# A change to a kernel

A Trainium2 kernel in raw Bass for eight cores. Each change is traced through the code before it is run; then its result is given, and at the end why.

## The inputs

From the reference program:

~~~python
D_MODEL = 1024
BATCH = 8
SEQ = 2048
DEPTH = 1
DA_HEADS = 4
DA_HEAD_DIM = 64
DA_V_DIM = 2 * DA_HEAD_DIM
RET_HEADS = 4
RET_QK_DIM = 64
RET_V_DIM = 128
RET_CHUNK = 128
Q_BLOCK = 128
D_FF = 2816
ROPE_THETA = 10000.0
EPS = 1e-6
N_MOD = 9
DA_QK_W = DA_HEADS * 2 * DA_HEAD_DIM
DA_V_W = DA_HEADS * DA_V_DIM
RET_QK_W = RET_HEADS * RET_QK_DIM
RET_V_W = RET_HEADS * RET_V_DIM
IN_SPLITS = (DA_QK_W, DA_QK_W, DA_V_W, RET_QK_W, RET_QK_W, RET_V_W, RET_V_W, D_MODEL, D_MODEL)
IN_WIDTH = 2 * DA_QK_W + DA_V_W + 2 * RET_QK_W + 2 * RET_V_W + 2 * D_MODEL
def setup_inputs(seed: int = 0) -> dict:
    key = jax.random.key(seed)
    ks = jax.random.split(key, 32)
    f32 = jnp.float32
    L = DEPTH
    D = D_MODEL
    def nrm(k, shape, scale):
        return jax.random.normal(k, shape, f32) * scale
    def gain(k, shape):
        return 1.0 + 0.05 * jax.random.normal(k, shape, f32)
    base_logit = jnp.log(2.0 ** (5.0 + jnp.arange(RET_HEADS, dtype=f32)) - 1.0)
    offset = jax.random.randint(ks[2], (BATCH, 1), 0, 1024, dtype=jnp.int32)
    positions = jnp.arange(SEQ, dtype=jnp.int32)[None, :] + offset
    return {
        'x': nrm(ks[0], (BATCH, SEQ, D), 1.0),
        'c': nrm(ks[1], (BATCH, D), 1.0),
        'positions': positions,
        'w_ada': nrm(ks[3], (L, D, N_MOD * D), D ** -0.5),
        'b_ada': nrm(ks[4], (L, N_MOD * D), 0.02),
        'norm_ffn1': gain(ks[5], (L, D)),
        'ffn1_w1': nrm(ks[6], (L, D, D_FF), D ** -0.5),
        'ffn1_w3': nrm(ks[7], (L, D, D_FF), D ** -0.5),
        'ffn1_w2': nrm(ks[8], (L, D_FF, D), D_FF ** -0.5),
        'norm_mix': gain(ks[9], (L, D)),
        'w_in': nrm(ks[10], (L, D, IN_WIDTH), D ** -0.5),
        'b_merge': nrm(ks[11], (L, 2, D), 0.02),
        'da_q_gain': gain(ks[12], (L, DA_HEAD_DIM)),
        'da_k_gain': gain(ks[13], (L, DA_HEAD_DIM)),
        'da_lambda_q1': nrm(ks[14], (L, DA_HEAD_DIM), 0.1),
        'da_lambda_k1': nrm(ks[15], (L, DA_HEAD_DIM), 0.1),
        'da_lambda_q2': nrm(ks[16], (L, DA_HEAD_DIM), 0.1),
        'da_lambda_k2': nrm(ks[17], (L, DA_HEAD_DIM), 0.1),
        'da_subln': gain(ks[18], (L, DA_V_DIM)),
        'ret_decay_f': base_logit[None] + nrm(ks[19], (L, RET_HEADS), 0.1),
        'ret_decay_b': base_logit[None] + nrm(ks[20], (L, RET_HEADS), 0.1),
        'ret_norm': gain(ks[21], (L, RET_V_DIM)),
        'w_branch_a': nrm(ks[22], (L, DA_V_W, D), DA_V_W ** -0.5),
        'w_branch_r': nrm(ks[23], (L, RET_V_W, D), RET_V_W ** -0.5),
        'w_out': nrm(ks[24], (L, D, D), D ** -0.5),
        'norm_ffn2': gain(ks[25], (L, D)),
        'ffn2_w1': nrm(ks[26], (L, D, D_FF), D ** -0.5),
        'ffn2_w3': nrm(ks[27], (L, D, D_FF), D ** -0.5),
        'ffn2_w2': nrm(ks[28], (L, D_FF, D), D_FF ** -0.5),
    }
~~~

## The kernel

This version passes the check below. Parts that the changes do not touch are left out, as marked.

~~~python
import math
import numpy as np
import concourse.bass as bass
import concourse.mybir as mybir
from concourse.bass_utils import run_bass_kernel_spmd
F32 = mybir.dt.float32
BF16 = mybir.dt.bfloat16
I32 = mybir.dt.int32
AF = mybir.ActivationFunctionType
ALU = mybir.AluOpType
AX = mybir.AxisListType
D = 1024
S = 2048
NB = 8
DFF = 2816
NCH = D // 128
# ... lines 17 to 28 left out
        self.sem = nc.alloc_semaphore(name)
# ... lines 30 to 32 left out
    def up(self, key=None, by=1):
        self.n += by
        self.now[key] = self.n
        return by
    def at(self, key):
        return 1 if self.known is None else self.known[key]
def write_program(nc, table):
    sigs = {}
    def sig(name):
        sigs[name] = Sig(nc, name, table)
        return sigs[name]
# ... lines 44 to 50 left out
    bada_d = din("b_adaT", [128, 72])
    gains_d = din("gainsT", [128, 3 * NCH])
# ... lines 53 to 57 left out
    ones_d = din("ones", [128, 128])
    blk_d = din("blk", [128, 128]); rmat_d = din("rmat", [128, 128])
    inv_d = din("inv", [128, 2])
    etab_d = din("etab", [128, 128]); diag2_d = din("diag2", [128, 128]); xe_d = din("xe", [128, 256])
    jv_d = din("jv", [128, 2])
    gqk_d = din("gqk", [128, 2]); lqk_d = din("lqk", [128, 256])
    gsub_d = din("gsubT", [128, 1]); gret_d = din("gretT", [128, 1])
    dec_d = din("dec", [128, 12]); bm_d = din("bmT", [128, 16])
    wba_d = din("w_ba", [NCH * 128, 512]); wbr_d = din("w_br", [NCH * 128, 512])
    wout_d = din("w_out", [4 * 128, 2048])
    arena = nc.alloc_sbuf_tensor('arena', [128, 207 * 256], F32)
    pp = [nc.alloc_psum_tensor('pp%d' % i, [128, 1024], F32) for i in range(4)]
    def view(off, dtype, shape, parts=128):
        n = math.prod(shape)
        es = DSIZE[dtype]
        assert off % 4 == 0 and off + n * es <= 207 * 1024, (off, shape)
        ap = arena.bitcast(dtype)[0:parts, off // es: off // es + n]
        if len(shape) == 2:
            ap = ap.rearrange("p (a b) -> p a b", a=shape[0])
        elif len(shape) == 3:
            ap = ap.rearrange("p (a b c) -> p a b c", a=shape[0], b=shape[1])
        elif len(shape) == 4:
            ap = ap.rearrange("p (a b c d) -> p a b c d", a=shape[0], b=shape[1], c=shape[2])
        return ap
    def ps(i, a=0, b=512):
        return pp[i // 2][:, (i % 2) * 512 + a:(i % 2) * 512 + b]
    def ps_bf4(i):
        base = (i % 2) * 1024
        return pp[i // 2].bitcast(BF16)[:, base:base + 512]
    def chunk(n):
        return slice(n * 128, (n + 1) * 128)
    K = 1024
    OFF_CONST = 64 * K
    OFF_FREE = 70 * K
    XT = view(0, F32, [NCH, S])
    at = [OFF_CONST]
    def const(dtype, shape):
        v = view(at[0], dtype, shape)
        at[0] += math.prod(shape) * DSIZE[dtype]
        return v
    ONESF = const(F32, [128]); IDB = const(BF16, [128])
    MOD = const(F32, [72]); BADA = const(F32, [72]); GAINS = const(F32, [24])
    CT = const(F32, [NCH]); SC = const(F32, [NCH])
    NA = const(F32, [24]); HG = const(F32, [24]); EPSC = const(F32, [1])
    BLKF = const(F32, [128]); RMB = const(BF16, [128]); INV = const(F32, [2])
    GQK = const(F32, [2]); GSUB = const(F32, [1]); GRC = const(F32, [1]); DEC = const(F32, [12])
    BM = const(F32, [16]); LGN = const(F32, [12]); LG = const(F32, [12])
    ET = const(F32, [128]); DG = const(F32, [128]); XE = const(F32, [2, 128]); JV = const(F32, [2])
    GAM = const(F32, [4]); ZET = const(F32, [8])
    NLAM = const(F32, [1]); LTMP = const(F32, [8])
    SSR = const(F32, [2, 4]); RSR = const(F32, [2, 4])
    assert at[0] <= OFF_FREE
# ... lines 110 to 115 stand in the diff
    HTG = view(OFF_FREE, BF16, [NCH, 1024])
    GT = view(OFF_FREE + 16 * K, BF16, [NFC, 1024])
    W1s = [view(OFF_FREE + 60 * K + i * 8 * K, BF16, [NCH, 256]) for i in range(3)]
    W3s = [view(OFF_FREE + 60 * K + i * 8 * K + 4 * K, BF16, [NCH, 256]) for i in range(3)]
    W2s = [view(OFF_FREE + 84 * K + i * 11 * K, BF16, [NFC, 256]) for i in range(2)]
    O_SCR = OFF_FREE + 106 * K
    SL = [view(O_SCR + i * 2 * K, F32, [512]) for i in range(2)]
    FSQ = [view(O_SCR + 4 * K + i * 2 * K, F32, [512]) for i in range(2)]
    FRS = [view(O_SCR + 8 * K + i * 2 * K, F32, [512]) for i in range(2)]
    FTM = [view(O_SCR + 12 * K + i * 2 * K, F32, [512]) for i in range(2)]
    FSQM = [view(OFF_FREE + 132 * K + i * 2 * K, F32, [512]) for i in range(2)]
    FSTM = view(OFF_FREE + 106 * K, F32, [512])
    FTMM = [view(OFF_FREE + 110 * K + i * 2 * K, F32, [512]) for i in range(2)]
    LQK = view(OFF_FREE + 134 * K, F32, [256]); PRD = view(OFF_FREE + 135 * K, F32, [128])
    POSI = view(OFF_FREE + 126 * K, I32, [512]); POSF = view(OFF_FREE + 122 * K, F32, [512])
    KI = view(OFF_FREE + 126 * K, I32, [512]); WM = view(OFF_FREE + 126 * K, F32, [512])
    KF = view(OFF_FREE + 128 * K, F32, [512])
    COSC = [view(OFF_FREE + o * K, F32, [512]) for o in (124, 120)]
    SINC = [view(OFF_FREE + o * K, F32, [512]) for o in (130, 108)]
    HTH = [view(OFF_FREE + i * 16 * K, BF16, [NCH, 1024]) for i in range(2)]
    KT = view(OFF_FREE + 32 * K, BF16, [2, S])
    VA = view(OFF_FREE + 40 * K, BF16, [NT, 2, 130])
    PT = view(OFF_FREE + 48 * K + 512, BF16, [3, 2, 512])
    WS = [view(OFF_FREE + o * K, BF16, [NCH, 256]) for o in (76, 80, 56)]
    COS = view(OFF_FREE + 60 * K, F32, [S]); SIN = view(OFF_FREE + 68 * K, F32, [S])
    OAT = view(OFF_FREE + 84 * K, BF16, [4, S])
    QT = view(OFF_FREE + 100 * K, BF16, [2, S])
    ZSb = [view(OFF_FREE + (122 + i * 2) * K, F32, [512]) for i in range(2)]
    ZRb = [view(OFF_FREE + (126 + i * 2) * K, F32, [512]) for i in range(2)]
    ZCb = [view(OFF_FREE + (130 + i * 2) * K, F32, [512]) for i in range(2)]
    ZNb = view(OFF_FREE + 134 * K, BF16, [2, 512])
    ZDb = [view(OFF_FREE + (49 + i * 2) * K, F32, [512]) for i in range(2)]
    O_EP = OFF_FREE + 110 * K
    ACS = view(O_EP, F32, [8, 129])
    T1e = view(O_EP + 4 * K + 256, F32, [4, 128]); Oe = view(O_EP + 6 * K + 256, F32, [4, 128])
    ONe = view(O_EP + 8 * K + 256, BF16, [4, 128])
    RC = view(O_EP + 9 * K + 256, F32, [4, 2]); RL = view(O_EP + 9 * K + 288, F32, [4])
    RSE = view(O_EP + 9 * K + 320, F32, [4])
    RQT = view(OFF_FREE + 100 * K, BF16, [2, S]); RKT = view(OFF_FREE + 108 * K, BF16, [2, S])
    YT = view(OFF_FREE + 100 * K, BF16, [4, S])
    VR = view(OFF_FREE + 32 * K, BF16, [NT, 512]); SG = view(OFF_FREE + 116 * K, BF16, [NT, 512])
    RB = view(OFF_FREE + 60 * K, BF16, [NT, 4, 128])
    MK = view(OFF_FREE + 48 * K, F32, [2, 2, 128]); XI = view(OFF_FREE + 50 * K, F32, [2, 2, 128])
    ST = [view(OFF_FREE + (52 + 2 * i) * K, F32, [4, 128]) for i in range(2)]
    JR = view(OFF_FREE + 52 * K, F32, [4, 128]); YG = view(OFF_FREE + 54 * K, BF16, [2, 4, 128])
    KZ = view(OFF_FREE + 132 * K, BF16, [2, 8, 64]); PR = view(OFF_FREE + 132 * K, BF16, [2, 2, 256])
    QX = [view(OFF_FREE + (56 + 2 * i) * K, BF16, [2, 2, 2, 128]) for i in range(2)]
    MG = [view(OFF_FREE + o * K, BF16, [S]) for o in (32, 36, 40, 44, 48, 124, 128, 132)]
    O_MW = [OFF_FREE + o * K for o in (76, 60)]
    MWA = [view(o, BF16, [NCH, 128]) for o in O_MW]
    MWR = [view(o + 2 * K, BF16, [NCH, 128]) for o in O_MW]
    MBA = [view(o + 4 * K, BF16, [4, 128]) for o in O_MW]
    MBR = [view(o + 5 * K, BF16, [4, 128]) for o in O_MW]
    SA = [view(OFF_FREE + (116 + i * 2) * K, F32, [512]) for i in range(2)]
    SR = [view(OFF_FREE + (120 + i * 2) * K, F32, [512]) for i in range(2)]
    WO = [view(OFF_FREE + o * K, BF16, [NCH, 256]) for o in (52, 56, 66, 70)]
    def ht(k, g):
        return HTH[g // 2][:, k, (g % 2) * 512:(g % 2 + 1) * 512]
    def ht_tile(k, tt):
        return HTH[tt // 8][:, k, (tt % 8) * 128:(tt % 8 + 1) * 128]
    CTL = sig('c_loaded')
    CON, CONB, CON2 = sig('const_loaded'), sig('constb_loaded'), sig('const2_loaded')
    WAL = [[sig('wada_loaded%d_%d' % (g, k)) for k in range(NCH)] for g in range(2)]
    WSTL = [sig('wada_staged%d' % i) for i in range(2)]
    XL = [[sig('x_loaded%d_%d' % (h, c)) for c in range(NCH)] for h in range(2)]
    W13L = [sig('w13_loaded%d' % i) for i in range(3)]
    W2L = [sig('w2_loaded%d' % i) for i in range(2)]
    POL, TBL = sig('pos_loaded'), sig('tables_spread')
    WSL = [sig('win_loaded%d' % i) for i in range(3)]
    MWL = [sig('mw_loaded%d' % i) for i in range(2)]
    WOL = [sig('wout_loaded%d' % i) for i in range(4)]
    OST = sig('out_stored')
    SIC, ADA, EPC, MODS = sig('silu_c'), sig('ada_mm'), sig('eps_set'), sig('mod_step')
    ADV = sig('ada_scaled')
    FAD = sig('ffn_norm_add')
    NSQ, NSS = sig('norm_square'), sig('norm_sum')
    NLN, NRS, NMU, HTD = sig('norm_ln'), sig('norm_rs'), sig('norm_mult'), sig('norm_ht')
    NMUP, HTV = sig('norm_mult_pool'), sig('norm_ht_dve')
    UPA, UPB, SIL, GLU, DWN, RES = (sig('up_a'), sig('up_b'), sig('silu'), sig('glu'), sig('down'), sig('residual'))
    LAMD, LAMA, ROD, ROA = sig('lam_dve'), sig('lam_act'), sig('rope_dve'), sig('rope_act')
    ZMM, ZSQ, ZSS, ZLN, ZRS, ZQN, ZCP = (sig('z_mm'), sig('z_square'), sig('z_sum'), sig('z_ln'), sig('z_rs'),
                                        sig('z_normed'), sig('z_copied'))
    ZRO, ZT1, ZT2, ZQK = sig('z_rot'), sig('z_cos'), sig('z_sin'), sig('z_done')
    ZT1P = sig('z_cos_pool')
    MSD = sig('qz_va_set')
    VMM, VCA, VCD, GCA = sig('v_mm'), sig('v_copied_act'), sig('v_copied_dve'), sig('gate_silu')
    SMM, EXP, PVM = sig('score_mm'), sig('exp'), sig('pv_mm')
    ACD, EPD, EPA = sig('acc_copied'), sig('epi_dve'), sig('epi_act')
    OTP, OCD = sig('o_transposed'), sig('o_copied')
    RSD, RSA = sig('ret_setup_dve'), sig('ret_setup_act')
    RTK, RKZ, RKV, RSC, RRB = (sig('ret_kt'), sig('ret_kz'), sig('ret_kv'), sig('ret_state'), sig('ret_state_bf'))
    RSM, RMK, RQX, RPV = sig('ret_score'), sig('ret_masked'), sig('ret_qx'), sig('ret_pv')
    RQZ = sig('ret_qx_zero')
    RSQ, RRD, RLN, RRS = sig('ret_square'), sig('ret_reduce'), sig('ret_ln'), sig('ret_rs')
    RYG, RTR, RYT = sig('ret_gated'), sig('ret_transposed'), sig('ret_done')
    MGA, MGB, MGC, MGD = sig('mg_a'), sig('mg_b'), sig('mg_ga'), sig('mg_gr')
    MSA, MSR, MM1, MM2, MMG = sig('mg_sa'), sig('mg_sr'), sig('mg_m1'), sig('mg_m2'), sig('merged')
    WOM = sig('wout_mm')
    def block_of(w_d, i, shape):
        return w_d[i * 128:(i + 1) * 128, :].rearrange("p (c n) -> p c n", c=shape)
    def win_block(c0, w):
        return win_d[c0 * D:(c0 + w) * D].rearrange("(p c n) -> p c n", p=128, c=NCH)
    x_v = x_d.rearrange("(c p) s -> p c s", p=128)
    o_v = out_d.rearrange("(c p) s -> p c s", p=128)
    w1_d, w3_d, w2_d = (f1w1_d, f2w1_d), (f1w3_d, f2w3_d), (f1w2_d, f2w2_d)
    def tok(g):
# ... lines 222 to 230 stand in the diff
                    WAL[g][k].sem, WAL[g][k].up('in', 16))
        for dst, src in ((BLKF, blk_d), (INV, inv_d), (GQK, gqk_d), (GSUB, gsub_d), (GRC, gret_d),
                         (DEC, dec_d), (BM, bm_d), (ET, etab_d), (DG, diag2_d), (JV, jv_d),
                         (LQK, lqk_d)):
            sp.dma_start(out=dst, in_=src).then_inc(CON2.sem, CON2.up('all', 16))
        sp.dma_start(out=XE, in_=xe_d.rearrange("p (a b) -> p a b", a=2)).then_inc(CON2.sem, CON2.up('all', 16))
        for c in range(NCH):
            sp.dma_start(out=XT[:, c, 1024:2048], in_=x_v[:, c, 1024:2048]).then_inc(XL[1][c].sem, XL[1][c].up('in', 16))
    def sp_ada(sp):
        for i in range(2 * NCH, 9 * NCH):
            g, k = i // NCH, i % NCH
            if i >= 2 * NCH + 2:
                sp.wait_ge(ADV.sem, ADV.at(((i - 2) // NCH, (i - 2) % NCH)))
            elif i == 2 * NCH:
                sp.wait_ge(HTD.sem, HTD.at(((0, 0), NCH - 2)))
                sp.wait_ge(HTV.sem, HTV.at(((0, 0), NCH - 1)))
            sp.dma_start(out=ADS[i % 2], in_=wada_d[i * 128:(i + 1) * 128, :]).then_inc(
                WSTL[i % 2].sem, WSTL[i % 2].up((g, k), 16))
    def act_x_loads(act):
        for c in range(NCH):
            act.dma_start(out=XT[:, c, 0:1024], in_=x_v[:, c, 0:1024]).then_inc(XL[0][c].sem, XL[0][c].up('in', 16))
    def pool_prologue(pool):
        pool.dma_start(out=IDB, in_=ident_d).then_inc(CONB.sem, CONB.up('all', 16))
        pool.dma_start(out=RMB, in_=rmat_d).then_inc(CONB.sem, CONB.up('all', 16))
# ... lines 255 to 303 stand in the diff
            for g in range(2):
                x_ready(act, 0, g, c)
                if c >= 2:
                    act.wait_ge(NSS.sem, NSS.at(((0, g), NCH - 1 - (c - 2))))
                act.activation(out=SQ0[c % 2 * 2 + g], in_=XT[:, c, tok(g)], func=AF.Square).then_inc(
                    NSQ.sem, NSQ.up(((0, g), c)))
        for g in range(2):
            act_rs(act, 0, g)
# ... lines 312 to 334 stand in the diff
    def dve_mod(dve, g):
        n, what = g // 3, g % 3
        cols = slice(g * 8, (g + 1) * 8)
        if g == 0:
            dve.wait_ge(CON.sem, CON.at('all'))
        dve.wait_ge(ADA.sem, ADA.at(g))
        dve.tensor_tensor(out=MOD[:, cols], in0=ada_ps(g), in1=BADA[:, cols], op=ALU.add).then_inc(
            MODS.sem, MODS.up(('mod', g)))
        if what == 1:
            dve.wait_ge(MODS.sem, MODS.at(('mod', g)))
            dve.scalar_tensor_tensor(out=NA[:, n * 8:(n + 1) * 8], in0=MOD[:, cols], scalar=1.0,
                                     in1=GAINS[:, n * 8:(n + 1) * 8], op0=ALU.add, op1=ALU.mult).then_inc(
                MODS.sem, MODS.up(('na', n)))
        if what == 2:
            dve.wait_ge(MODS.sem, MODS.at(('mod', g)))
            dve.tensor_scalar(out=HG[:, n * 8:(n + 1) * 8], in0=MOD[:, cols], scalar1=(1.0 if n == 1 else 0.5),
                              scalar2=None, op0=ALU.mult).then_inc(MODS.sem, MODS.up(('hg', n)))
    ADA_PLACES = ([(0, 'u', i) for i in range(5, 2 * NFC, 2)] + [(0, 'd', i) for i in range(2 * NCH)]
                  + [(1, 'u', i) for i in range(0, 2 * NFC - 4, 2)])
    assert len(ADA_PLACES) == 7 * NCH
    ADA_TERM = {place: (2 + i // NCH, i % NCH) for i, place in enumerate(ADA_PLACES)}
    ADA_SUM = {(tg, kind, i + 2): g for (tg, kind, i), (g, k) in ADA_TERM.items() if k == NCH - 1}
    def dve_ada(dve, place):
        if place in ADA_SUM:
            dve_mod(dve, ADA_SUM[place])
        if place in ADA_TERM:
            dve_ada_term(dve, *ADA_TERM[place])
    def x_ready(eng, n, g, c):
        if n == 0:
            eng.wait_ge(XL[g // 2][c].sem, XL[g // 2][c].at('in'))
        else:
            eng.wait_ge(RES.sem, RES.at((n - 1, c, g)))
    def late(n, g):
        return n == 1 and g >= 2
    def early(n, g):
        return n == 2 and g < 2
    def fsq(n, g):
        return FSQM[g % 2] if late(n, g) else FSQ[g % 2]
    def ftm(n, g, c):
        return FTMM[c % 2] if late(n, g) else (FTM[0], FSQ[0])[c % 2] if n == 1 else FTM[c % 2]
    def fst(n, g, c):
        return FSTM if late(n, g) else FTM[g % 2] if early(n, g) else FTM[c % 2]
    def sum_bank(n, g):
        return (7, 5)[g % 2] if late(n, g) else 6 + g if early(n, g) else 4 if n == 0 and g == 1 else 6
    def act_square(act, n, g, c):
        x_ready(act, n, g, c)
        if c:
            if late(n, g):
                pg, pc = (2, c) if g == 3 else (3, c - 1)
                if pc:
                    act.wait_ge(FAD.sem, FAD.at((n, pg, pc)))
            elif early(n, g):
                if c >= 2:
                    act.wait_ge(FAD.sem, FAD.at((n, g, c - 1)))
            elif c >= 3:
                act.wait_ge(FAD.sem, FAD.at((n, g, c - 2)))
            elif g % 2:
                act.wait_ge(FAD.sem, FAD.at((n, g - 1, NCH - 1)))
            elif n == 1:
                act.wait_ge(HTD.sem, HTD.at(((0, 3), NCH - 1)))
        dst = fsq(n, g) if c == 0 else fst(n, g, c)
        act.activation(out=dst, in_=XT[:, c, tok(g)], func=AF.Square).then_inc(NSQ.sem, NSQ.up(((n, g), c)))
    def dve_square_add(dve, n, g, c):
        dve.wait_ge(NSQ.sem, NSQ.at(((n, g), c)))
        if c >= 2:
            dve.wait_ge(FAD.sem, FAD.at((n, g, c - 1)))
        dve.tensor_tensor(out=fsq(n, g), in0=fsq(n, g), in1=fst(n, g, c), op=ALU.add).then_inc(
            FAD.sem, FAD.up((n, g, c)))
    def pe_square_sum(pe, n, g):
        pe.wait_ge(FAD.sem, FAD.at((n, g, NCH - 1)))
        if n == 1 and g == 0:
            pe.wait_ge(NLN.sem, NLN.at(((0, 3), 0)))
        elif g % 2 and not late(n, g) and not early(n, g):
            pe.wait_ge(NLN.sem, NLN.at(((n, g - 1), 0)))
        pe.matmul(ps(sum_bank(n, g)), lhsT=ONESF, rhs=fsq(n, g), start=True, stop=True).then_inc(
            NSS.sem, NSS.up(((n, g), 0)))
# ... lines 411 to 417 stand in the diff
        act.activation(out=FRS[g % 2], in_=FRS[g % 2], func=AF.Exp, scale=-0.5).then_inc(
            NRS.sem, NRS.up(((n, g), 0)))
    def dve_normed(dve, n, g, c):
        i = (g % 2) * NCH + c
        if c == 0:
            dve.wait_ge(NRS.sem, NRS.at(((n, g), 0)))
            if not late(n, g):
                dve.wait_ge(FAD.sem, FAD.at((n, g | 1, NCH - 1)))
        if i >= 2:
            pg, pc = (g, c - 2) if c >= 2 else (g - 1, NCH - 2 + c)
            dve.wait_ge(HTD.sem, HTD.at(((n, pg), pc)))
        dve.tensor_tensor(out=ftm(n, g, c), in0=XT[:, c, tok(g)], in1=FRS[g % 2], op=ALU.mult).then_inc(
            NMU.sem, NMU.up(((n, g), c)))
    def pool_normed(pool, n, g, c):
        if c == 1:
            pool.wait_ge(NRS.sem, NRS.at(((n, g), 0)))
        if c >= 3 or g % 2:
            pg, pc = (g, c - 2) if c >= 2 else (g - 1, NCH - 2 + c)
            pool.wait_ge(HTD.sem, HTD.at(((n, pg), pc)))
        pool.tensor_tensor(out=ftm(n, g, c), in0=XT[:, c, tok(g)], in1=FRS[g % 2], op=ALU.mult).then_inc(
            NMUP.sem, NMUP.up(((n, g), c)))
    def act_modulate(act, n, g, c):
        if late(n, g) and c % 2:
            act.wait_ge(NMUP.sem, NMUP.at(((n, g), c)))
        else:
            act.wait_ge(NMU.sem, NMU.at(((n, g), c)))
        dst = ht(c, g) if n == 1 else HTG[:, c, (g % 2) * 512:(g % 2 + 1) * 512]
        act.activation(out=dst, in_=ftm(n, g, c), func=AF.Identity,
                       scale=NA[:, n * 8 + c:n * 8 + c + 1],
                       bias=MOD[:, 3 * n * 8 + c:3 * n * 8 + c + 1]).then_inc(HTD.sem, HTD.up(((n, g), c)))
    def pool_ffn(pool, n):
        i = n // 2
        for tg in range(2):
            for j in range(11):
                sl = (j + n) % 3
                if j >= 3:
                    pool.wait_ge(UPB.sem, UPB.at((n, tg, (j - 3) * 2 + 1, 1)))
                elif tg:
                    pool.wait_ge(UPB.sem, UPB.at((n, 0, (9 + j if j < 2 else 8) * 2 + 1, 1)))
                elif n:
                    if j == 0:
# ... lines 459 to 466 stand in the diff
            for j in range(4):
                sl = j % 2
                if j >= 2:
                    pool.wait_ge(DWN.sem, DWN.at((n, tg, (j - 2) * 2 + 1, 1)))
                elif tg:
                    pool.wait_ge(DWN.sem, DWN.at((n, 0, (j + 2) * 2 + 1, 1)))
                elif n == 0:
                    pool.wait_ge(ADA.sem, ADA.at(1))
                for a, b in ((0, 6), (6, 11), (11, 17), (17, 22)):
                    pool.dma_start(out=W2s[sl][:, a:b, :], in_=block_of(w2_d[i], j, NFC)[:, a:b, :]).then_inc(
                        W2L[sl].sem, W2L[sl].up((n, tg, j), 16))
    def pe_ffn(pe, n):
        if n == 0:
            pe_prologue(pe)
        for tg in range(2):
            for m in range(2 * NFC):
                f, half, q = m // 2, m % 2, m % 2
                j, fl = f // 2, f % 2
                sl = (j + n) % 3
                if n == 0 and (tg, 'u', m) in ADA_SUM:
                    pe_ada(pe, ADA_SUM[(tg, 'u', m)])
                if fl == 0 and half == 0:
                    pe.wait_ge(W13L[sl].sem, W13L[sl].at((n, tg, j)))
                if m >= 2:
                    pe.wait_ge(GLU.sem, GLU.at((n, tg, f - 1, half)))
                elif tg:
                    pe.wait_ge(GLU.sem, GLU.at((n, 0, NFC - 1, half)))
                elif n and m == 0:
                    pe.wait_ge(RES.sem, RES.at((1, NCH - 1, 2)))
                for k in range(NCH):
                    if m < 2:
                        ht_made = HTV if n == 0 and tg == 0 and k % 2 else HTD
                        pe.wait_ge(ht_made.sem, ht_made.at(((n, tg * 2 + half), k)))
                    mm = pe.matmul(ps(2 * q), lhsT=W1s[sl][:, k, fl * 128:(fl + 1) * 128],
                                   rhs=HTG[:, k, half * 512:(half + 1) * 512], start=(k == 0), stop=(k == NCH - 1))
                mm.then_inc(UPA.sem, UPA.up((n, tg, f, half)))
                if n and tg == 0 and m == 0:
                    pe.wait_ge(RES.sem, RES.at((1, NCH - 1, 3)))
                for k in range(NCH):
                    mm = pe.matmul(ps(2 * q + 1), lhsT=W3s[sl][:, k, fl * 128:(fl + 1) * 128],
                                   rhs=HTG[:, k, half * 512:(half + 1) * 512], start=(k == 0), stop=(k == NCH - 1))
                mm.then_inc(UPB.sem, UPB.up((n, tg, f, half)))
            if tg == 0:
                pe_square_sum(pe, n, 2)
            elif n == 0:
                pe_square_sum(pe, 1, 0)
            for d in range(NCH):
                j, dl = d // 2, d % 2
                if dl == 0:
# ... lines 516 to 518 left out
                for half in range(2):
                    if n == 0 and (tg, 'd', 2 * d + half) in ADA_SUM:
                        pe_ada(pe, ADA_SUM[(tg, 'd', 2 * d + half)])
# ... lines 522 to 527 left out
                    for f in range(NFC):
                        mm = pe.matmul(ps(4 + half), lhsT=W2s[j % 2][:, f, dl * 128:(dl + 1) * 128],
                                       rhs=GT[:, f, half * 512:(half + 1) * 512], start=(f == 0), stop=(f == NFC - 1))
                    mm.then_inc(DWN.sem, DWN.up((n, tg, d, half)))
                    if n == 0 and tg and d == 0 and half == 0:
                        pe_square_sum(pe, 1, 1)
    def act_ffn(act, n):
        if n == 0:
            act_first_norm(act)
        for tg in range(2):
            for m in range(2 * NFC):
# ... lines 539 to 542 left out
                elif tg:
# ... lines 544 to 557 left out
            elif n == 0:
# ... lines 559 to 569 left out
    def dve_ffn(dve, n):
        if n == 0:
            dve_first_norm(dve)
        for tg in range(2):
            for m in range(2 * NFC):
# ... lines 575 to 577 left out
                if n == 0 and tg == 0 and m == 0:
                    dve.wait_ge(ADA.sem, ADA.at(1))
# ... lines 580 to 591 left out
            for d in range(NCH):
                for half in range(2):
                    g = tg * 2 + half
                    dve.wait_ge(DWN.sem, DWN.at((n, tg, d, half)))
                    dve.scalar_tensor_tensor(out=XT[:, d, tok(g)], in0=ps(4 + half),
                                             scalar=HG[:, n * 8 + d:n * 8 + d + 1], in1=XT[:, d, tok(g)],
# ... lines 598 to 609 left out
            elif n == 0:
# ... lines 611 to 619 left out
    def dve_lam_sums(dve):
        dve.wait_ge(CON2.sem, CON2.at('all'))
# ... lines 622 to 640 left out
    def act_lam(act):
        act.wait_ge(CON2.sem, CON2.at('all'))
# ... lines 643 to 647 left out
    def sp_pos(sp):
        sp.wait_ge(ADV.sem, ADV.at((8, NCH - 1)))
        sp.dma_start(out=POSI, in_=pos_d).then_inc(POL.sem, POL.up('in', 16))
    def sp_tables(sp, br):
        if br == 0:
            sp.wait_ge(UPB.sem, UPB.at((0, 1, NFC - 1, 1)))
        else:
            sp.wait_ge(ZQK.sem, ZQK.at((('k', 1), 1, 3)))
        for key, dst, src in (('sin', SIN, SINC[br]), ('cos', COS, COSC[br])):
            sp.wait_ge(ROA.sem, ROA.at((br, key)))
            for b in range(4):
                for q in range(4):
                    sp.dma_start(out=dst[q * 32:(q + 1) * 32, tok(b)], in_=src[b * 32:(b + 1) * 32, :]).then_inc(
                        TBL.sem, TBL.up(br, 16))
    def dve_tables(dve, br, part):
# ... lines 663 to 678 left out
        dst, shift, w = ((SINC[br], 0.0, 's'), (COSC[br], math.pi / 2, 'c'))[part - 1]
        step(dve.tensor_scalar(out=dst, in0=ang, scalar1=shift, scalar2=None, op0=ALU.add), w + 'a')
        step(dve.tensor_scalar(out=KF, in0=dst, scalar1=PI_LO, scalar2=None, op0=ALU.is_gt), w + 'g')
        step(dve.tensor_scalar(out=WM, in0=dst, scalar1=-PI_LO, scalar2=None, op0=ALU.is_lt), w + 'l')
        step(dve.scalar_tensor_tensor(out=dst, in0=KF, scalar=-TWO_PI, in1=dst, op0=ALU.mult, op1=ALU.add), w + 'p')
        step(dve.scalar_tensor_tensor(out=dst, in0=WM, scalar=TWO_PI, in1=dst, op0=ALU.mult, op1=ALU.add), w + 'm')
        step(dve.tensor_scalar(out=dst, in0=dst, scalar1=PI_LO, scalar2=-PI_LO, op0=ALU.min, op1=ALU.max), w + 'x')
# ... lines 686 to 690 left out
    LOADS = [('q', 0), ('k', 0), ('v', 0), ('q', 1), ('k', 1), ('v', 1),
# ... lines 692 to 700 left out
    def pool_win(pool, load):
# ... lines 702 to 705 left out
        if i >= 3:
            mm, key = last_mm(LOADS[i - 3])
            pool.wait_ge(mm.sem, mm.at(key))
        elif i < 2:
# ... lines 710 to 716 left out
    ZBANK = (0, 1, 6)
    def pe_qk_product(pe, us, pr, i):
# ... lines 719 to 726 left out
        elif pr and i == 2:
            pe.wait_ge(ACD.sem, ACD.at((0, 1, 3, 2)))
        for k in range(NCH):
            mm = pe.matmul(ps(ZBANK[i % 3]), lhsT=WS[sl][:, k, hl * 128:(hl + 1) * 128], rhs=ht(k, g),
                           start=(k == 0), stop=(k == NCH - 1))
        mm.then_inc(ZMM.sem, ZMM.up(us[i]))
    def pe_qk(pe, pr):
        us = pair_units(pr)
        if pr == 0:
            pe.wait_ge(CON2.sem, CON2.at('all'))
            pe.wait_ge(CONB.sem, CONB.at('all'))
# ... lines 738 to 779 left out
    def dve_qk(dve, pr):
# ... lines 781 to 783 left out
        for i in range(len(us) + 1):
# ... lines 785 to 791 left out
            if i >= 1:
# ... lines 793 to 795 left out
                dve.tensor_tensor(out=ZDb[b], in0=ps(4 + b), in1=SIN[:, tok(g)], op=ALU.mult).then_inc(
# ... lines 797 to 799 left out
                dst = QT if load[0] == 'q' else KT
                dve.tensor_tensor(out=dst[:, hl, tok(g)], in0=ZCb[b], in1=ZDb[b], op=ALU.add).then_inc(
                    ZQK.sem, ZQK.up(u))
    def pool_qk(pool, pr):
        for i, u in enumerate(pair_units(pr)):
# ... lines 805 to 809 left out
            pool.tensor_tensor(out=ZCb[i % 2], in0=ZNb[:, i % 2, :], in1=COS[:, tok(u[2])], op=ALU.mult).then_inc(
                ZT1P.sem, ZT1P.up(u))
    RET_UNITS = [((z, pr), 0, g) for pr in range(2) for z in ('rq', 'rk') for g in range(4)]
    def pe_rqk(pe):
        us = RET_UNITS
        for i in range(len(us) + 1):
            if i < len(us):
# ... lines 817 to 822 left out
                for k in range(NCH):
                    mm = pe.matmul(ps(i % 3), lhsT=WS[sl][:, k, 0:128], rhs=ht(k, g), start=(k == 0),
                                   stop=(k == NCH - 1))
                mm.then_inc(ZMM.sem, ZMM.up(us[i]))
            if i == 3:
                pe_da_out(pe, 1, 1, 3)
            if i >= 1:
# ... lines 830 to 832 left out
                elif i == 2:
# ... lines 834 to 845 left out
    def pool_rqk(pool):
        pool.wait_ge(TBL.sem, TBL.at(1))
        for i, u in enumerate(RET_UNITS):
            pool.wait_ge(ZCP.sem, ZCP.at(u))
            pool.tensor_tensor(out=ZCb[i % 2], in0=ZNb[:, i % 2, :], in1=COS[:, tok(u[2])], op=ALU.mult).then_inc(
# ... lines 851 to 853 left out
    def dve_rqk(dve):
        dve.wait_ge(TBL.sem, TBL.at(1))
        for i, u in enumerate(RET_UNITS):
            load, _, g = u
            dve.wait_ge(ZRO.sem, ZRO.at(u))
            dve.tensor_tensor(out=ZSb[i % 2], in0=ps(3 + i % 2), in1=SIN[:, tok(g)], op=ALU.mult).then_inc(
# ... lines 860 to 862 left out
            dst = RQT if load[0] == 'rq' else RKT
            dve.tensor_tensor(out=dst[:, load[1], tok(g)], in0=ZCb[i % 2], in1=ZSb[i % 2], op=ALU.add).then_inc(
# ... lines 865 to 876 left out
    def pe_tokens(pe, load, tiles=range(NT)):
        sl = SLOT[load]
        for tt in tiles:
# ... lines 880 to 885 left out
            elif load == ('rg', 1):
                pe.wait_ge(GCA.sem, GCA.at((('rg', 0), NT - 2 + b)))
            elif load == ('rg', 0) or load == ('rv', 1):
                cp = VCA if b == 0 else VCD
                pe.wait_ge(cp.sem, cp.at((('rv', 1 if load[0] == 'rg' else 0), NT - 2 + b)))
            elif load != ('v', 0):
                pe.wait_ge(OCD.sem, OCD.at((0 if load == ('v', 1) else 1, 1, 3)))
            for k in range(NCH):
                mm = pe.matmul(ps(6 + b, 0, 256), lhsT=ht_tile(k, tt), rhs=WS[sl][:, k, 0:256],
                               start=(k == 0), stop=(k == NCH - 1))
            mm.then_inc(VMM.sem, VMM.up((load, tt)))
# ... lines 897 to 906 left out
    def v_src(load, b):
        src = ps(6 + b, 0, 256)
        return src.rearrange("p (h d) -> p h d", h=2) if load[0] == 'v' else src
    DA_STEPS = [(hl, qg, kt) for hl in range(2) for qg in range(4) for kt in range(NT)]
    DA_RS, DA_OUT = 9, 11
    def pe_da_scores(pe, pr, i):
# ... lines 913 to 915 left out
        elif i == 0:
            pe.wait_ge(ZQK.sem, ZQK.at((('k', pr), 1, 3)))
        for m in range(2):
            rows = slice(m * 64, (m + 1) * 64)
            mm = pe.matmul(ps(2 * (i % 2) + m), lhsT=KT[rows, hl, chunk(kt)], rhs=QT[rows, hl, tok(qg)],
                           start=True, stop=True)
        mm.then_inc(SMM.sem, SMM.up((pr, hl, qg, kt)))
    def pe_da_pv(pe, pr, i):
# ... lines 924 to 929 left out
        for j in range(8):
# ... lines 931 to 934 left out
            mm = pe.matmul(ps(4 + j // 3, c, c + 129), lhsT=PT[:, i % 3, m, chunk(qt)], rhs=VA[:, kt, hl, 0:129],
                           start=(kt == 0 and j % 3 == 0), stop=(kt == NT - 1), skip_group_check=True)
        mm.then_inc(PVM.sem, PVM.up((pr, hl, qg, kt)))
# ... lines 938 to 967 left out
    def dve_da(dve, pr):
        for hl in range(2):
            for qg in range(4):
# ... lines 971 to 981 left out
                acc = ACS.rearrange("p (t m) c -> p t m c", m=2)
                step(dve.reciprocal(out=RC, in_=acc[:, :, :, 128]), 'rc')
                step(dve.tensor_scalar(out=RL, in0=RC[:, :, 1], scalar1=NLAM[:, 0:1], scalar2=None, op0=ALU.mult), 'rl')
                dve.tensor_tensor(out=T1e, in0=acc[:, :, 1, 0:128], in1=RL.unsqueeze(2).to_broadcast([128, 4, 128]),
                                  op=ALU.mult).then_inc(EPD.sem, EPD.up(u + ('t1',)))
                step(dve.tensor_tensor(out=Oe, in0=acc[:, :, 0, 0:128], in1=RC[:, :, 0:1].to_broadcast([128, 4, 128]),
# ... lines 988 to 995 left out
                dve.tensor_scalar(out=OAT[:, pr * 2 + hl, tok(qg)], in0=ps_bf4(7), scalar1=GSUB[:, 0:1], scalar2=None,
# ... lines 997 to 1036 left out
    def pe_rt_kv(pe, sl):
# ... lines 1038 to 1043 left out
        for di, n in enumerate((sl, NT - 1 - sl)):
            for pr in range(2):
                for hh in range(2):
                    c, h = (di * 2 + pr) * 128, pr * 2 + hh
                    mm = pe.matmul(ps(2 + sl % 2, c, c + 128)[hh * 64:(hh + 1) * 64, :],
                                   lhsT=KZ[:, sl % 2, di * 4 + h, :], rhs=VR[:, n, h * 128:(h + 1) * 128],
                                   start=True, stop=True)
        mm.then_inc(RKV.sem, RKV.up(sl))
# ... lines 1052 to 1079 left out
    def pe_rt_scores(pe, n):
        if n >= 2:
            pe.wait_ge(RMK.sem, RMK.at(n - 2))
        elif n == 1:
            pe.wait_ge(RSC.sem, RSC.at(NSL - 1))
        for h in range(4):
            pr, rows = h // 2, slice((h % 2) * 64, (h % 2 + 1) * 64)
            mm = pe.matmul(ps(2 * (n % 2) + h % 2, pr * 128, (pr + 1) * 128), lhsT=RKT[rows, pr, chunk(n)],
                           rhs=RQT[rows, pr, chunk(n)], start=True, stop=True)
        mm.then_inc(RSM.sem, RSM.up(n))
    def rt_y(n):
        return 4 + n % 3
    def pe_rt_pv(pe, n):
# ... lines 1093 to 1100 left out
        for h in range(4):
            pr, hh = h // 2, h % 2
            out = ps(rt_y(n), h * 128, (h + 1) * 128)
            mm = pe.matmul(out, lhsT=PR[:, n % 2, hh, pr * 128:(pr + 1) * 128], rhs=VR[:, n, h * 128:(h + 1) * 128], start=(h == 0), stop=False,
                           skip_group_check=True)
            for di in range(2):
                if n != di * (NT - 1):
                    mm = pe.matmul(out, lhsT=QX[n % 2][:, hh, pr, di, :], rhs=RB[:, n, di * 2 + pr, :], start=False,
                                   stop=(di == 1 or n == NT - 1), skip_group_check=True)
        mm.then_inc(RPV.sem, RPV.up(n))
# ... lines 1111 to 1211 left out
    def pool_merge(pool, d):
# ... lines 1213 to 1215 left out
        elif d == 0:
# ... lines 1217 to 1219 left out
        for dst, src in ((MWA[sl], win_block(3072 + d * 128, 128)), (MWR[sl], win_block(4096 + d * 128, 128)),
                         (MBA[sl], block_of(wba_d, d, 4)), (MBR[sl], block_of(wbr_d, d, 4))):
            pool.dma_start(out=dst, in_=src).then_inc(MWL[sl].sem, MWL[sl].up(d, 16))
# ... lines 1223 to 1229 left out
    def pe_merge(pe):
        for d in range(NCH):
            sl = d % 2
            pe.wait_ge(MWL[sl].sem, MWL[sl].at(d))
            for tq in range(4):
# ... lines 1235 to 1239 left out
                elif b == 1:
# ... lines 1241 to 1244 left out
                for c in range(4):
                    mm = pe.matmul(ps(b * 4), lhsT=MBA[sl][:, c, :], rhs=OAT[:, c, tok(tq)], start=(c == 0),
                                   stop=(c == 3))
                mm.then_inc(MGA.sem, MGA.up((d, tq)))
                for c in range(4):
                    mm = pe.matmul(ps(b * 4 + 1), lhsT=MBR[sl][:, c, :], rhs=YT[:, c, tok(tq)], start=(c == 0),
                                   stop=(c == 3))
                mm.then_inc(MGB.sem, MGB.up((d, tq)))
                for k in range(NCH):
                    mm = pe.matmul(ps(b * 4 + 2), lhsT=MWA[sl][:, k, :], rhs=ht(k, tq), start=(k == 0),
                                   stop=(k == NCH - 1))
                mm.then_inc(MGC.sem, MGC.up((d, tq)))
                for k in range(NCH):
                    mm = pe.matmul(ps(b * 4 + 3), lhsT=MWR[sl][:, k, :], rhs=ht(k, tq), start=(k == 0),
                                   stop=(k == NCH - 1))
                mm.then_inc(MGD.sem, MGD.up((d, tq)))
    OUT_STEPS = [(d, 2 * th + tl) for th in range(2) for d in range(NCH) for tl in range(2)]
    def pe_out(pe):
        for s, (d, tq) in enumerate(OUT_STEPS):
# ... lines 1264 to 1272 left out
            for k in range(NCH):
                mm = pe.matmul(ps(s % 2), lhsT=WO[j][:, k, dl * 128:(dl + 1) * 128], rhs=MG[k][:, tok(tq)],
                               start=(k == 0), stop=(k == NCH - 1))
            mm.then_inc(WOM.sem, WOM.up((d, tq)))
# ... lines 1277 to 1287 left out
    def dve_out(dve):
        dve.wait_ge(MODS.sem, MODS.at(('hg', 1)))
        for s, (d, tq) in enumerate(OUT_STEPS):
            dve.wait_ge(WOM.sem, WOM.at((d, tq)))
            dve.scalar_tensor_tensor(out=XT[:, d, tok(tq)], in0=ps(s % 2), scalar=HG[:, 8 + d:9 + d],
                                     in1=XT[:, d, tok(tq)], op0=ALU.mult, op1=ALU.add).then_inc(
# ... lines 1294 to 1313 left out
    def dve_merge(dve):
        for d in range(NCH):
            for tq in range(4):
# ... lines 1317 to 1327 left out
                dve.tensor_tensor(out=MG[d][:, tok(tq)], in0=SA[b], in1=SR[b], op=ALU.add).then_inc(
                    MMG.sem, MMG.up((d, tq)))
    def sp_out(sp):
        for tg in range(2):
            for d in range(NCH):
                sp.wait_ge(RES.sem, RES.at((2, d, tg * 2 + 1)))
                sp.dma_start(out=o_v[:, d, tg * 1024:(tg + 1) * 1024],
                             in_=XT[:, d, tg * 1024:(tg + 1) * 1024]).then_inc(OST.sem, OST.up((tg, d), 16))
        sp.wait_ge(OST.sem, OST.at((1, NCH - 1)))
    with nc.Block() as block:
# ... lines 1338 to 1408 left out
        def _(sp):
            sp_prologue(sp)
            sp_ada(sp)
            sp_pos(sp)
            sp_tables(sp, 0)
            sp_tables(sp, 1)
            sp_out(sp)
# ... lines 1416 to 1422 left out
def _consts():
    return {
        "ident": np.eye(128, dtype=np.float32),
        "ones": np.ones((128, 128), dtype=np.float32),
        "blk": np.kron(np.eye(2, dtype=np.float32), np.ones((64, 64), dtype=np.float32)),
# ... lines 1428 to 1434 left out
def _rmat():
    r = np.zeros((128, 128), dtype=np.float32)
    for m in range(128):
        src = (m // 64) * 64 + ((m % 64) + 32) % 64
        r[src, m] = -1.0 if m % 64 < 32 else 1.0
# ... lines 1440 to 1502 left out
~~~

## The check

Each version is built for the chip and then run in the instruction-level simulator with its race detector on. The run must end, and the outputs must be finite and agree with the reference within bounds. A version can fail by a data race, a semaphore race, a deadlock, NaN or inf, wrong values, a read of memory that it has not written, or a refusal by the build. The simulator fills memory that was never written with NaN and refuses most reads of bytes that still belong to an earlier tile. The race detector takes semaphore waits and drains, with what follows from them, as order. Queue order serves between TensorE's matmuls and transposes, except in the row-tile case below; on another engine it does not order a compute instruction's write after an earlier compute instruction's read, whatever the distance. It also counts as data races, when nothing orders them, two engines on one PSUM bank and 32-partition quadrant, reads included; two matmuls from different row tiles of one tiling mode into one bank and quadrant; and two Pool instructions in which different Q7 cores both read or both write the same 16 partitions, the cores being counted from each operand's start partition. A wait on an engine's compute instruction covers its earlier compute instructions. Most reads of SBUF or PSUM bytes last written under another tensor's name are refused, padding included.

## Change 1, to the kernel above

~~~diff
--- before.py
+++ after.py
@@ -110,6 +110,7 @@
     ADP = [view(OFF_FREE + 16 * K + i * 4 * K, F32, [1024]) for i in range(11)]
     ADP += [view(OFF_FREE + 84 * K + i * 4 * K, F32, [1024]) for i in range(5)]
     ACCA = view(OFF_FREE + 122 * K, F32, [1024])
+    ACCF = [view(OFF_FREE + (76 + i * 4) * K, F32, [1024]) for i in range(2)]
     SQ0 = [view(OFF_FREE + (106 + i * 2) * K, F32, [512]) for i in range(4)]
     NM0 = [[view(OFF_FREE + (o + c * 2) * K, F32, [512]) for c in range(NCH)] for o in (118, 16)]
     ADS = [view(OFF_FREE + 126 * K + i * 4 * K, F32, [1024]) for i in range(2)]
@@ -222,9 +223,11 @@
         return slice(g * 512, (g + 1) * 512)
     def sp_prologue(sp):
         sp.dma_start(out=CT, in_=cT_d).then_inc(CTL.sem, CTL.up('in', 16))
-        for dst, src in ((ONESF, ones_d), (BADA, bada_d), (GAINS, gains_d)):
-            sp.dma_start(out=dst, in_=src).then_inc(CON.sem, CON.up('all', 16))
+        sp.dma_start(out=ONESF, in_=ones_d).then_inc(CON.sem, CON.up('ones', 16))
         for g in range(2):
+            if g:
+                for dst, src in ((BADA, bada_d), (GAINS, gains_d)):
+                    sp.dma_start(out=dst, in_=src).then_inc(CON.sem, CON.up('all', 16))
             for k in range(NCH):
                 i = g * NCH + k
                 sp.dma_start(out=ADP[i], in_=wada_d[i * 128:(i + 1) * 128, :]).then_inc(
@@ -255,49 +258,48 @@
     def act_prologue(act):
         act.wait_ge(CTL.sem, CTL.at('in'))
         act.activation(out=SC, in_=CT, func=AF.Silu).then_inc(SIC.sem, SIC.up('silu'))
+    def acc_of(g):
+        return ACCF[g] if g < 2 else ACCA
     def dve_ada_term(dve, g, k):
+        acc = acc_of(g)
         i = g * NCH + k
-        dve.wait_ge(WSTL[i % 2].sem, WSTL[i % 2].at((g, k)))
+        if g < 2:
+            dve.wait_ge(WAL[g][k].sem, WAL[g][k].at('in'))
+            src = ADP[i]
+        else:
+            dve.wait_ge(WSTL[i % 2].sem, WSTL[i % 2].at((g, k)))
+            src = ADS[i % 2]
         if k == 0:
-            if g == 2:
+            if g == 0:
+                dve.wait_ge(SIC.sem, SIC.at('silu'))
+            elif g == 2:
                 dve.wait_ge(HTD.sem, HTD.at(((0, 0), NCH - 2)))
-            else:
+            elif g > 2:
                 dve.wait_ge(ADA.sem, ADA.at(g - 1))
-            dve.tensor_scalar(out=ACCA, in0=ADS[i % 2], scalar1=SC[:, 0:1], scalar2=None, op0=ALU.mult).then_inc(
+            dve.tensor_scalar(out=acc, in0=src, scalar1=SC[:, 0:1], scalar2=None, op0=ALU.mult).then_inc(
                 ADV.sem, ADV.up((g, k)))
         else:
             dve.wait_ge(ADV.sem, ADV.at((g, k - 1)))
-            dve.scalar_tensor_tensor(out=ACCA, in0=ADS[i % 2], scalar=SC[:, k:k + 1], in1=ACCA, op0=ALU.mult,
+            dve.scalar_tensor_tensor(out=acc, in0=src, scalar=SC[:, k:k + 1], in1=acc, op0=ALU.mult,
                                      op1=ALU.add).then_inc(ADV.sem, ADV.up((g, k)))
     def ada_ps(g):
         return ps(5, 0, 8) if g == 1 else ps(7, 0, 8)
     def pe_ada(pe, g):
         pe.wait_ge(ADV.sem, ADV.at((g, NCH - 1)))
+        acc = acc_of(g)
         for j in range(8):
-            mm = pe.matmul(ada_ps(g)[:, j:j + 1], lhsT=ACCA[:, j * 128:(j + 1) * 128], rhs=ONESF[:, 0:1],
+            mm = pe.matmul(ada_ps(g)[:, j:j + 1], lhsT=acc[:, j * 128:(j + 1) * 128], rhs=ONESF[:, 0:1],
                            start=True, stop=True)
         mm.then_inc(ADA.sem, ADA.up(g))
-    def pe_ada_first(pe, g, k):
-        if g == 0 and k == 0:
-            pe.wait_ge(SIC.sem, SIC.at('silu'))
-        pe.wait_ge(WAL[g][k].sem, WAL[g][k].at('in'))
-        for j in range(8):
-            mm = pe.matmul(ada_ps(g)[:, j:j + 1], lhsT=ADP[g * NCH + k][:, j * 128:(j + 1) * 128],
-                           rhs=SC[:, k:k + 1], start=(k == 0 and j == 0), stop=(k == NCH - 1),
-                           skip_group_check=True)
-        if k == NCH - 1:
-            mm.then_inc(ADA.sem, ADA.up(g))
     def pe_prologue(pe):
+        pe.wait_ge(CON.sem, CON.at('ones'))
         for c in range(NCH):
-            pe_ada_first(pe, 0, c)
-            if c == 0:
-                pe.wait_ge(CON.sem, CON.at('all'))
             for g in range(2):
                 pe.wait_ge(NSQ.sem, NSQ.at(((0, g), c)))
                 pe.matmul(ps(sum_bank(0, g)), lhsT=ONESF, rhs=SQ0[c % 2 * 2 + g], start=(c == 0),
                           stop=(c == NCH - 1)).then_inc(NSS.sem, NSS.up(((0, g), NCH - 1 - c)))
-        for k in range(NCH):
-            pe_ada_first(pe, 1, k)
+        for g in range(2):
+            pe_ada(pe, g)
     def act_first_norm(act):
         act.wait_ge(EPC.sem, EPC.at('set'))
         for c in range(NCH):
@@ -312,23 +314,26 @@
         act.wait_ge(MODS.sem, MODS.at(('na', 0)))
         for g in range(2):
             for c in range(0, NCH, 2):
-                act.wait_ge(NMU.sem, NMU.at(((0, g), c)))
+                act.wait_ge(NMUP.sem, NMUP.at(((0, g), c)))
                 act.activation(out=HTG[:, c, tok(g)], in_=NM0[g][c], func=AF.Identity, scale=NA[:, c:c + 1],
                                bias=MOD[:, c:c + 1]).then_inc(HTD.sem, HTD.up(((0, g), c)))
+    def pool_first_normed(pool, g):
+        pool.wait_ge(NRS.sem, NRS.at(((0, g), 0)))
+        if g:
+            pool.wait_ge(ADV.sem, ADV.at((0, 3)))
+        for c in range(NCH):
+            pool.tensor_tensor(out=NM0[g][c], in0=XT[:, c, tok(g)], in1=FRS[g], op=ALU.mult).then_inc(
+                NMUP.sem, NMUP.up(((0, g), c)))
     def dve_first_norm(dve):
         for g in range(2):
-            dve.wait_ge(NRS.sem, NRS.at(((0, g), 0)))
-            if g:
-                dve.wait_ge(ADA.sem, ADA.at(0))
-            for c in range(NCH):
-                dve.tensor_tensor(out=NM0[g][c], in0=XT[:, c, tok(g)], in1=FRS[g], op=ALU.mult).then_inc(
-                    NMU.sem, NMU.up(((0, g), c)))
+            for k in range(NCH):
+                dve_ada_term(dve, g, k)
         dve_mod(dve, 0)
         dve_mod(dve, 1)
         dve.wait_ge(MODS.sem, MODS.at(('na', 0)))
         for g in range(2):
             for c in range(1, NCH, 2):
-                dve.wait_ge(NMU.sem, NMU.at(((0, g), c)))
+                dve.wait_ge(NMUP.sem, NMUP.at(((0, g), c)))
                 dve.tensor_scalar(out=HTG[:, c, tok(g)], in0=NM0[g][c], scalar1=NA[:, c:c + 1],
                                   scalar2=MOD[:, c:c + 1], op0=ALU.mult, op1=ALU.add).then_inc(
                     HTV.sem, HTV.up(((0, g), c)))
@@ -411,7 +416,8 @@
     def act_rs(act, n, g):
         act.wait_ge(NSS.sem, NSS.at(((n, g), 0)))
         if g >= 2:
-            act.wait_ge(NMU.sem, NMU.at(((n, g - 2), NCH - 1)))
+            before = NMU if n else NMUP
+            act.wait_ge(before.sem, before.at(((n, g - 2), NCH - 1)))
         act.activation(out=FRS[g % 2], in_=ps(sum_bank(n, g)), func=AF.Ln, scale=1.0 / D, bias=EPSC).then_inc(
             NLN.sem, NLN.up(((n, g), 0)))
         act.wait_ge(NLN.sem, NLN.at(((n, g), 0)))
@@ -459,8 +465,13 @@
                         pool.wait_ge(MGD.sem, MGD.at((NCH - 2, 3)))
                     else:
                         pool.wait_ge(WOM.sem, WOM.at((5 if j == 1 else 7, 3)))
+                elif j == 0:
+                    pool.wait_ge(WAL[0][3].sem, WAL[0][3].at('in'))
                 elif j == 1:
-                    pool.wait_ge(WAL[1][4].sem, WAL[1][4].at('in'))
+                    pool_first_normed(pool, 0)
+                elif j == 2:
+                    pool_first_normed(pool, 1)
+                    pool.wait_ge(ADA.sem, ADA.at(1))
                 for dst, src in ((W1s[sl], w1_d[i]), (W3s[sl], w3_d[i])):
                     pool.dma_start(out=dst, in_=block_of(src, j, NCH)).then_inc(
                         W13L[sl].sem, W13L[sl].up((n, tg, j), 16))
~~~

### Trace

1. Hunks in order.
 - Line 110: new name `ACCF`, two fp32 [1024] views at OFF_FREE+76K and +80K.
 - `sp_prologue`: the ONESF load gets key 'ones' on `CON`. The BADA and GAINS loads move behind the eight g=0 `w_ada` loads and keep key 'all'.
 - `dve_ada_term`: handles g=0,1 from `ADP` into `ACCF`. `pe_ada` takes `acc_of(g)`. `pe_ada_first` is removed.
 - `pe_prologue`: waits `CON` 'ones', does the square sums, then `pe_ada` 0 and 1 (banks 7 and 5).
 - First norm: the products move from DVE to Pool (`pool_first_normed`), and signal `NMUP` instead of `NMU`.
 - `act_rs`: for n=0 and g>=2 it waits `NMUP`.
 - `pool_ffn`: new waits and calls at j=0,1,2.

2. `ACCF` bytes. Relative to OFF_FREE, ACCF[0] is 76-80K and ACCF[1] is 80-84K. `W1s`/`W3s` slot 2 is 76-84K, the same bytes. `ADP` covers 16-60K and 84-104K, so it does not touch them. For n=0 slot 2 is loaded at j=2, since sl=(2+0)%3=2. Can that DMA overwrite ACCF before TensorE reads it? Pool runs `pool.wait_ge(ADA.sem, ADA.at(1))` before the j=2 loads. ADA(1) is raised by the last matmul of `pe_ada(pe, 1)`, and a wait on it covers group 0. The loads at j=0 and j=1 go to 60-68K and 68-76K, clear of ACCF.

3. DVE terms, g=0. k=0: waits WAL[0][0] and SIC, writes ACCF[0] from ADP[0]. k=1: waits ADV (0,0), accumulates in place. k=7: waits ADV (0,6). g=1, k=0 writes ACCF[1], a fresh buffer, from ADP[8], so it needs no wait but WAL[1][0]. SC was made by `act.activation(out=SC...)`, covered by SIC. All operands are SBUF on VectorE. `ADV` values 1..16 now precede the g>=2 ones; DVE issues them in key order. `sp_ada` asks only for groups from 2 on, by key, so the shift is absorbed.

4. `pe_ada` for g=0,1. It waits ADV (g,7). The stationary operand is ACCF[g][:, 128j:128j+128], the moving one ONESF[:, 0:1], and the output one column. Each j is a single matmul with start=True. A later start clears only the bank's written-bits, not data, as the Trainium skill's PSUM page states, so columns 0..7 keep their sums. Banks 7 and 5 differ from the norm sums' 6 and 4. `dve_mod` reads after `ADA.at(g)`.

5. Pool products. NM0[0] is 118-134K, with no earlier writer there; its overlaps ACCA and ADS come later. NM0[1] is 16-32K, over ADP[0..3]. Pool waits `ADV.at((0, 3))` for g=1, by which DVE has finished reading ADP[0..3], and their DMAs had landed. XT is covered through NRS, NSS, NSQ and ACT's XL waits; FRS[g] through NRS. The Pool operands are all SBUF. The readers of NM0, ACT on even c and DVE on odd c, both wait NMUP ((0,g),c).

6. Removed waits. DVE formerly waited NRS and ADA(0) for NM0[1]; Pool now has the equivalents. GT (16-60K) is written by DVE over ADP and NM0[1]: `dve.wait_ge(ADA.sem, ADA.at(1))` at m=0 stays, and ADA(1) follows ADV (1,7), so the ADP reads are finished. W2s (84-106K) over ADP[11..15] still has the ADA(1) wait. FRS reuse at g=2 waits NMUP ((0,0),7), which is raised by the last Pool reader. The late-norm keys on NMUP carry n=1, so they do not collide.

7. Can it deadlock? Pool at j=1 needs NRS, from ACT, from NSS, from TensorE, from ACT squares, from XL. TensorE then needs ADV (1,7), from DVE, which waits only WAL, SIC and its own earlier ADV terms before it. DVE next needs ADA(0), ADA(1) and NMUP. Pool's g=1 product needs ADV (0,3) only. j=2 needs ADA(1). No cycle shows in the printed lines.

8. `CON` counts. SP raises it by 16 for ONESF: `now['ones']` = 16. Then BADA makes 32 and GAINS 48, so `now['all']` = 48. TensorE waits `pe.wait_ge(CON.sem, CON.at('ones'))`, that is CON >= 16. DVE waits 48 in `dve_mod(dve, 0)`, which only all three can satisfy.

9. Question: are BADA's and GAINS's increments ordered after TensorE's wait for 16? Between the ONESF load and the BADA load SP issues only eight `dma_start` calls, each on its own WAL semaphore, and no `wait_ge`. SP has no wait at all in the printed prologue. So all three CON transfers can be in flight together.

10. Does queue order close it? The Trainium skill's DMA page says a semaphore gets +1 per engine as each finishes, that completion is not FIFO per issuing engine, and that with two DMAs in flight on one semaphore a wait for the first's count can pass on early increments of the second. Here one engine may lag with its ONESF share while others have passed on to BADA, and the count still reaches 16. The eight 512 KiB loads between make this unlikely in time, but time is not order. Before the change TensorE waited for 'all' = 48, the sum of every increment, so no mix could satisfy it early.

11. Could another wait cover ONESF for TensorE? Its next wait is NSQ ((0,0),0), from ACT, which depends on XL and EPC, not on CON. Nothing else orders the ONESF load before `lhsT=ONESF`. The rest of the kernel keeps one semaphore per concurrent transfer (`XL[h][c]`, `WAL[g][k]`) or waits only for the total (`CON2`, `CONB`).

12. Weighing. Buffers, banks and the moved norm work close. The remaining fault is the partial wait for 16 on `CON`, where increments of BADA or GAINS can stand in for ONESF's. It does not depend on the schedule, because no order exists, and it comes at TensorE's first wait. The possible stale read of ONESF is its consequence. The forecast is a semaphore race on `const_loaded`; the remaining doubt is whether the detector takes same-queue transfers as ordered.

Verdict before the run: it fails with a semaphore race (chance of passing: 14 in 100).

### Result

The version failed with a semaphore race.

~~~text
SemaphoreRace: SP (I-17087) increments semaphore 101:const_loaded from 16 to 32 and is not ordered after PE (I-46)'s wait for it >= 16, which can be met by SP (I-17078) (incremented it to 16) and also by this update: on hardware the wait may pass after either.
~~~

## Trying a fix

Steps 9 and 10 found this: the message's SP update of `const_loaded` from 16 to 32 is the BADA load, the update to 16 is the ONESF load, and the PE wait for 16 is `CON.at('ones')`. ONESF needs a semaphore that no other transfer raises.

~~~diff
--- before.py
+++ after.py
@@ -176,4 +176,5 @@
         return HTH[tt // 8][:, k, (tt % 8) * 128:(tt % 8 + 1) * 128]
     CTL = sig('c_loaded')
+    ONL = sig('ones_loaded')
     CON, CONB, CON2 = sig('const_loaded'), sig('constb_loaded'), sig('const2_loaded')
     WAL = [[sig('wada_loaded%d_%d' % (g, k)) for k in range(NCH)] for g in range(2)]
@@ -224,5 +225,5 @@
     def sp_prologue(sp):
         sp.dma_start(out=CT, in_=cT_d).then_inc(CTL.sem, CTL.up('in', 16))
-        sp.dma_start(out=ONESF, in_=ones_d).then_inc(CON.sem, CON.up('ones', 16))
+        sp.dma_start(out=ONESF, in_=ones_d).then_inc(ONL.sem, ONL.up('in', 16))
         for g in range(2):
             if g:
@@ -293,5 +294,5 @@
         mm.then_inc(ADA.sem, ADA.up(g))
     def pe_prologue(pe):
-        pe.wait_ge(CON.sem, CON.at('ones'))
+        pe.wait_ge(ONL.sem, ONL.at('in'))
         for c in range(NCH):
             for g in range(2):
~~~

Only the ONESF load raises `ones_loaded`, so 16 means that load has landed. `CON` now totals 32, and its printed wait in `dve_mod` asks for that whole total. The patch takes one more semaphore; about 134 are named in the printed lines, below the 256 on the core, of which some are reserved. A left-out reader of ONESF on another engine that relied on `CON` would no longer wait for ONESF's own increment, but every printed reader is TensorE. A second fault in the moved norm work is the other risk. Chance of passing: 86 in 100.

The patched version passed the check.

The pass bears out that the partial wait on `CON` was the fault; the patched version was not run on a chip. The patch cures it: 16 on `ONL` can only come from the ONESF load, and `CON` is awaited at its whole total, 32. It gives up one semaphore and nothing of the change: TensorE may still start before BADA and GAINS have landed. No other such place shows in the printed lines.

## Why change 1 failed

The rule is that a wait for a partial count on a shared semaphore names a transfer only if the later increments are ordered after the wait or after the increments that it counts. The Trainium skill's DMA page gives the ground.

Before the change the wait was for all three loads together. On a chip TensorE could read part of ONESF before it lands; the eight loads between make it unlikely, yet nothing orders it.

The trace in hindsight. The forecast was right. Steps 8 to 10 decided it, and they hold. One clause is inexact: step 7 says that Pool's g=1 product needs `ADV` (0,3) only, while `pool_first_normed` also waits for `NRS` ((0,1),0); that wait comes through the same chain of ACT and TensorE and closes no cycle.

The doubt left in step 12, whether same-queue transfers count as ordered, is settled: the message reports SP's own later increment. Steps 2 to 7 found no fault in buffers, banks or waits, and the patched version, which keeps all of that work, passed. Step 7's claim of no cycle was limited to printed lines; that pass supports it in the simulator only. A stale read of ONESF was not observed in any run.

To carry over. When one load of a group sharing a semaphore gets an earlier, smaller wait, check whether later loads on that semaphore can be in flight at that wait; if nothing orders them after that wait, or after the increments that it counts, the partial count does not identify the load.
